# A change to a kernel

A Trainium2 kernel in Tile. Each change is traced through the code before it is run; then its result is given, and at the end why.

## The inputs

From the reference program:

~~~python
D_MODEL = 1024
BATCH = 1
SEQ = 512
DEPTH = 1
POOL_WINDOWS = (2, 4, 8, 16)
POOL_GROUPS = len(POOL_WINDOWS)
POOL_GROUP_DIM = D_MODEL // 16
POOL_WIDTH = POOL_GROUPS * POOL_GROUP_DIM
ATTN_PATTERNS = ((128, 1), (512, 4), (2048, 16))
N_ATTN_GROUPS = len(ATTN_PATTERNS)
HEAD_DIM = 64
HEADS_PER_GROUP = 4
N_ATTN_HEADS = N_ATTN_GROUPS * HEADS_PER_GROUP
ATTN_WIDTH = N_ATTN_HEADS * HEAD_DIM
ATTN_OUT_WIDTH = HEADS_PER_GROUP * HEAD_DIM
ROPE_THETA = 10000.0
BLOCK = 128
N_BRANCHES = 2
IN_WIDTH = POOL_WIDTH + 3 * ATTN_WIDTH + N_BRANCHES * D_MODEL
D_FF = ((8 * D_MODEL // 3 + 255) // 256) * 256
N_MOD = 9
EPS = 1e-6
DEPTH_2 = 2
N_MIXERS = 2
N_CONV_LAYERS = (DEPTH_2 + N_MIXERS - 1) // N_MIXERS
N_ATTN_LAYERS = DEPTH_2 // N_MIXERS
CONV_WIDTH = 3
N_HEADS = 16
KV_LATENT = 128
N_IDX_HEADS = 8
IDX_DIM = 64
TOPK_MAX = 256
Q_BLOCK = 128
ATTN_IN_WIDTH = N_HEADS * KV_LATENT + KV_LATENT + N_IDX_HEADS * IDX_DIM + IDX_DIM + N_IDX_HEADS
N_BUCKETS = 32
def setup_inputs(seed=0):
    out = dict(first_inputs(seed))
    for name, value in second_inputs(seed + 1).items():
        if name != "x":
            out[name + "_2"] = value
    return out
def setup_inputs(seed=0):
    import zlib
    import numpy as np
    out = dict(_drawn_inputs(seed))
    spreads = {}
    factors = {'g_norm_ffn1': 4.297,
     'g_norm_mix': 4.205,
     'pool_scale': 2.729,
     'g_norm_ffn2': 4.483,
     'kv_norm_g_2': 8.0,
     'kidx_ln_g_2': 8.0,
     'kidx_ln_b_2': 8.0,
     'router_bg_2': 6.78,
     'router_be_2': 8.0}
    for name, (base, spread) in spreads.items():
        noise = np.random.default_rng([zlib.crc32(name.encode()), seed]).standard_normal(out[name].shape)
        drawn = base * np.exp(spread * noise) if base else spread * noise
        out[name] = __import__('jax').numpy.asarray(drawn.astype(out[name].dtype))
    for name, factor in factors.items():
        out[name] = (out[name] * factor).astype(out[name].dtype)
    return out
~~~

## The kernel

This version passes the check below. Parts that the changes do not touch are left out, as marked.

~~~python
import math
from contextlib import ExitStack
import numpy as np
import concourse.bass as bass
import concourse.tile as tile
from concourse import mybir
FT = mybir.dt.float32
FR = mybir.dt.float32r
BF = mybir.dt.bfloat16
I32 = mybir.dt.int32
U32 = mybir.dt.uint32
AF = mybir.ActivationFunctionType
OP = mybir.AluOpType
AX = mybir.AxisListType
PSUM = bass.MemoryType.PSUM
T, D, DFF = 512, 1024, 2816
P = 128
NT = T // P
KD = D // P
KF = DFF // P
WC = 2048
EPS = 1e-6
LN_EPS = 1e-5
# ... lines 24 to 135 left out
def _consts():
    idn = np.eye(P, dtype=np.float32)
# ... lines 138 to 163 left out
class K:
    def __init__(self, tc, ap, out, ctx):
# ... lines 166 to 168 left out
        self.sb = ctx.enter_context(tc.tile_pool(name="sb", bufs=1))
        self.dram = ctx.enter_context(tc.tile_pool(name="dram", bufs=1, space=bass.MemoryType.DRAM))
        self.ps = ctx.enter_context(tc.tile_pool(name="ps", bufs=8, space=PSUM))
# ... lines 172 to 207 left out
    def split(self, h, l, f, eng=None):
        nc = self.nc
        nc.scalar.activation(h, f, AF.Copy)
        (eng or nc.vector).tensor_sub(l, f, h.bitcast(FT))
# ... lines 212 to 233 left out
    def bank(self, dt=FT, n=512, name="bank"):
        return self.ps.tile([P, n], dt, name=name, tag="bank")
    def w8(self, name, dt=FT):
        return self.sb.tile([P, WC], dt, name=name, tag="w8", bufs=20)
# ... lines 238 to 240 left out
    def c4(self, name, dt=FT):
        return self.sb.tile([P, D], dt, name=name, tag="c4", bufs=9)
# ... lines 243 to 248 left out
    def ada_next(self):
        _, u, q = self.plan[self.wi]
        st = self.ada_st
# ... lines 252 to 265 left out
        for kk in range(2):
            k = 2 * q + kk
            for j in range(4):
                self.nc.tensor.matmul(st["ps"][32 * j:32 * j + 32, :256], self.cond[:, k, :],
                                      f[:, kk, 256 * j:256 * j + 256], start=(k == 0), stop=(k == KD - 1),
                                      tile_position=(0, 32 * j))
# ... lines 272 to 305 left out
    def rsqrt(self, r, v):
        nc = self.nc
        n = v.shape[1]
        a = self.sb.tile([P, 4], FT, name="rsq_a", bufs=2)[:, :n]
        nc.vector.tensor_scalar(r.bitcast(I32), v.bitcast(I32), -0.5, 519526879.0, op0=OP.mult, op1=OP.add)
        for _ in range(3):
            if n == 1:
                nc.vector.scalar_tensor_tensor(a, r, r, v, op0=OP.mult, op1=OP.mult)
            else:
                nc.vector.tensor_mul(a, r, r)
                nc.vector.tensor_mul(a, a, v)
            nc.vector.scalar_tensor_tensor(r, a, 1.5, r, op0=OP.add, op1=OP.mult)
# ... lines 318 to 334 left out
    def to_uT(self, xn, m, u):
# ... lines 336 to 338 left out
        for hh in range(2):
# ... lines 340 to 343 left out
            for c in range(4):
                d = 4 * hh + c
                nc.scalar.activation(uf[:, d, :], b[:, c * P:(c + 1) * P], AF.Identity,
                                     bias=self.mod[:, 3 * u, d:d + 1], scale=self.mod[:, 3 * u + 1, d:d + 1])
# ... lines 348 to 356 left out
        for hh in range(2):
# ... lines 358 to 413 left out
    def ffn(self, ka, kb, after, hooks={}):
# ... lines 415 to 422 left out
        for j in range(KF):
# ... lines 424 to 450 left out
            at = quad[j % 4]
# ... lines 452 to 513 left out
        pt = [self.sb.tile([P, NT, W], FT, name="pool%d" % i, tag="c4", bufs=9) for i in range(3)]
# ... lines 515 to 518 left out
        add = nc.gpsimd.tensor_add
# ... lines 520 to 578 left out
    def att_score(self, hp, r):
        nc = self.nc
        s = slice(r * P, (r + 1) * P)
        st = dict(hp=hp, r=r, g0=[], P=[])
        g12 = self.bank()
        for x in range(2):
            b = self.bank()
            nc.tensor.matmul(b, self.qkv[hp][x][:, s], self.qkv[hp][2], start=True, stop=True)
            for g in (1, 2):
                at = (2 * x + g - 1) * P
# ... lines 589 to 604 left out
    def att_trans(self, st):
# ... lines 606 to 608 left out
        for x in range(2):
            b = self.bank()
            for c in range(4):
                nc.tensor.transpose(b[:, c * P:(c + 1) * P], st["P"][x][:, c * P:(c + 1) * P], self.idn)
            for c in (4, 5):
                at = (2 * x + c - 4) * P
                nc.tensor.transpose(b12[:, at:at + P], st["P"][x][:, c * P:(c + 1) * P], self.idn)
            nc.scalar.activation(st["T"][x][:, :4], b.rearrange("p (c t) -> p c t", c=4), AF.Copy)
        for x in range(2):
            nc.vector.tensor_copy(st["T"][x][:, 4:], b12[:, 256 * x:256 * x + 256].rearrange("p (c t) -> p c t", c=2))
# ... lines 619 to 626 left out
                nc.tensor.matmul(o[64 * x:64 * x + 64, :P], v[:, kt * P + 64 * x:kt * P + 64 * x + 64], st["T"][x][:, c],
                                 start=(c == 0), stop=(c == 5), tile_position=(0, 64 * x))
# ... lines 629 to 638 left out
        nc.scalar.activation(t, o, AF.Tanh, scale=0.5)
# ... lines 640 to 727 left out
    def ln_stats(self, st, x, c):
        self.nc.vector.bn_stats(st[:, c], x[:, 512 * c:512 * c + 512])
    def ln_scale(self, st, x):
        nc = self.nc
        mv = self.sb.tile([P, 2], FT, name="bnmv", bufs=2)
        r = self.sb.tile([P, 1], FT, name="rstd", bufs=2)
        nc.vector.bn_aggr(mv, st)
        nc.vector.tensor_scalar(mv[:, 1:2], mv[:, 1:2], -0.5, -0.5 * LN_EPS, op0=OP.mult, op1=OP.add)
        self.rsqrt(r, mv[:, 1:2])
        nc.vector.tensor_scalar(x, x, mv[:, 0:1], r, op0=OP.subtract, op1=OP.mult)
    def layer_norm(self, x, g, b):
        st = self.sb.tile([P, 2, 6], FT, name="bnst", bufs=2)
# ... lines 740 to 744 left out
    def norm_split(self, m):
        if m % 2 == 0:
            self.xt = self.w8("xh", FR), self.w8("xl", FR)
        self.x[m] = [t[:, D * (m % 2):D * (m % 2) + D] for t in self.xt]
        self.split(*self.x[m], self.h[m], self.nc.gpsimd)
    def residual(self):
# ... lines 751 to 754 left out
        hb = [self.w8("h") for _ in range(2)]
        for m in range(NT):
            self.h[m] = h = hb[m // 2][:, D * (m % 2):D * (m % 2) + D]
# ... lines 758 to 760 left out
    def conv_chunk(self, d, cp, hp, bp, g):
# ... lines 762 to 770 left out
        nc.scalar.activation(y, u[:, :, 1:], AF.Copy, scale=k[2])
# ... lines 772 to 778 left out
        self.split(*(x.rearrange("p (i r) -> p r i", r=NT) for x in g), y)
    def evac_alpha(self, m, hf, bank):
        c = slice(hf * 512, hf * 512 + 512)
        self.nc.vector.scalar_tensor_tensor(self.h[m][:, c], self.h[m][:, c], ALPHA, bank, op0=OP.mult, op1=OP.add)
        if hf == 0:
            self.st[m] = self.sb.tile([P, 2, 6], FT, name="bnst", bufs=2)
        self.ln_stats(self.st[m], self.h[m], hf)
    def conv(self):
# ... lines 787 to 789 left out
        for i, (n, d) in enumerate(CONV):
# ... lines 791 to 793 left out
            if n == "b":
                if d % 2 == 0:
                    q = self.quad("gc", FR)
                g = q[2 * (d % 2):2 * (d % 2) + 2]
                gs.append(g)
# ... lines 799 to 809 left out
    def dsa_bias_in(self):
        t = self.c4("bk")
        self.bk = t[:32, :NU], t[:32, NU:NU + 16], t[:16, 512:512 + NU]
        self.nc.scalar.dma_start(self.bk[0], self.ap["bkt"])
        self.nc.scalar.dma_start(self.bk[1], self.ap["rel"])
    def dsa_bias(self):
        nc = self.nc
        bk, rl, g = self.bk
        b = self.bank()
        nc.tensor.matmul(b[:16, :NU], rl, bk, start=True, stop=True)
# ... lines 820 to 823 left out
    def dsa_bias_load(self):
        nc = self.nc
        self.bias = []
        for i in range(2):
            t = self.w8("bias").rearrange("p (h j) -> p h j", h=8)
            for h in range(8):
                o = self.bd[8 * i + h:8 * i + h + 1, 127:127 + P * (NU - 1)].rearrange("o (p u) -> (o p) u", u=NU - 1)
                nc.gpsimd.dma_start(t[:, h], o[:, :256])
                self.bias.append(t[:, h])
    def dsa_keys(self, o_kv, o_ki):
# ... lines 834 to 839 left out
        kt = self.sb.tile([P, 2 * P + 16], FT, name="kvg", tag="lg", bufs=1)
# ... lines 841 to 844 left out
        mv = kt[:, 2 * P + 8:].rearrange("p (r a) -> p r a", a=2)
# ... lines 846 to 849 left out
        self.widx = self.sb.tile([P, NT, 8], FT, name="widx", bufs=1)
        def norms():
            b, b2 = self.bank(), self.bank()
            for r in range(NT):
                nc.tensor.transpose(b2[:, r * P:(r + 1) * P], ki[:, r * P:(r + 1) * P], self.idn)
            for r in range(NT):
                nc.tensor.transpose(b[:, r * P:(r + 1) * P], kv[:, r * P:(r + 1) * P], self.idn)
            bv = b2.rearrange("p (r c) -> p r c", r=NT)
            st = self.sb.tile([P, NT, 6], FT, name="kst", bufs=1)
            for r in range(NT):
                v.bn_stats(st[:, r], bv[:, r, :64])
                v.bn_aggr(mv[:, r], st[:, r])
            v.tensor_scalar(sm[:, 0], mv[:, :, 1], -0.5, -0.5 * LN_EPS, op0=OP.mult, op1=OP.add)
            self.rsqrt(sm[:, 1], sm[:, 0])
# ... lines 864 to 866 left out
            v.tensor_tensor(k, bv[:, :, :64], bc(mv[:, :, 0], 1), op=OP.subtract)
# ... lines 868 to 877 left out
            self.rsqrt(sm[:, 1], sm[:, 0])
# ... lines 879 to 881 left out
        def index_keys():
            kt = self.c4("kidxT")
            self.kidx = kt[:, :T], kt[:, T:]
            for x in range(2):
                b = self.bank()
                for r in range(NT):
                    nc.tensor.transpose(b[:, r * P:(r + 1) * P], kp[:, r, x], self.idn)
                nc.scalar.activation(self.kidx[x], b, AF.Copy)
        def latents():
            b = self.bank()
            for r in range(NT):
                nc.tensor.transpose(b[:, r * P:(r + 1) * P], self.ckv[:, r], self.idn)
            nc.scalar.activation(self.ckvT, b, AF.Copy)
        return [norms, lambda: None, index_keys, latents]
    def dsa_index(self, b, acc):
        nc = self.nc
        n = P * (b + 1)
        for h in range(8):
# ... lines 900 to 904 left out
            nc.scalar.activation(s, p[:, :n], AF.Relu, scale=0.125)
# ... lines 906 to 911 left out
    def dsa_topk(self, b, acc, mask):
        nc = self.nc
        TAKEN = -3e38
        for i in range(16):
            mx = self.sb.tile([P, 8], FT, name="mx8", bufs=2)
# ... lines 917 to 919 left out
    def dsa_probs(self, g, b):
# ... lines 921 to 924 left out
        mx = self.sb.tile([P, 5, 2], FT, name="dmx", bufs=4)
        bk = []
        for hh in range(2):
# ... lines 928 to 930 left out
            bk.append(s[:, n * (hh % 2) if b < 2 else 0:][:, :n])
            nc.tensor.matmul(bk[hh], self.idb, self.dmask[b], start=True, stop=False)
            nc.tensor.matmul(bk[hh], self.q[h][:, b * P:(b + 1) * P], self.ckvT[:, :n], start=False, stop=True)
        for hh in range(2):
            if n0:
                v.tensor_reduce(mx[:, 0, hh:hh + 1], bk[hh][:, :n0], AX.X, OP.max)
            v.tensor_tensor_reduce(p[:, hh, n0:n], bk[hh][:, n0:n], self.bias[2 * g + hh][:, 256 - (n - n0):], 1.0,
                                   mx[:, 0, hh:hh + 1] if n0 else NEG, OP.add, OP.max, mx[:, 1, hh:hh + 1])
        v.tensor_scalar(mx[:, 2], mx[:, 1], -1.0, None, op0=OP.mult)
        def exps():
            for hh in range(2):
                m = mx[:, 2, hh:hh + 1]
                if n0:
                    nc.scalar.activation(p[:, hh, :n0], bk[hh][:, :n0], AF.Exp, bias=m, accum_out=mx[:, 4, hh:hh + 1])
                nc.scalar.activation(p[:, hh, n0:n], p[:, hh, n0:n], AF.Exp, bias=m, accum_out=mx[:, 3, hh:hh + 1])
        def scale():
# ... lines 947 to 951 left out
        return p, scale, exps
    def dsa_trans(self, b, p):
        nc = self.nc
        pt = self.c4("dpT")
        for c in range(0, b + 1, 2):
            t = self.bank()
            n = min(2, b + 1 - c)
            for i in range(2 * n):
                nc.tensor.transpose(t[:, i * P:(i + 1) * P], p[:, i % 2, (c + i // 2) * P:(c + i // 2 + 1) * P], self.idn)
# ... lines 961 to 966 left out
    def dsa_pv(self, g, b, pt):
# ... lines 968 to 971 left out
        s, h = slice(b * P, (b + 1) * P), slice(2 * (g % 2), 2 * (g % 2) + 2)
        self.split(self.oh[g // 2][:, h, s], self.ol[g // 2][:, h, s], o.rearrange("p (h t) -> p h t", h=2))
    def dsa(self):
# ... lines 975 to 987 left out
        mk = self.sb.tile([P, 10 * P], BF, name="dmask", tag="c4", bufs=9)
# ... lines 989 to 991 left out
        def qchunk():
# ... lines 993 to 996 left out
            nc.scalar.activation(self.qq[h % 4], p, AF.Copy, scale=float(P ** -0.5))
            self.q.append(self.qq[h % 4])
# ... lines 999 to 1005 left out
        self.oh, self.ol = [], []
# ... lines 1007 to 1009 left out
        for i in range(n + 5):
            if i < n:
                g, b = units[i]
                if i % 8 == 0:
                    self.oh.append(self.w8("oh", FR).rearrange("p (h t) -> p h t", h=4))
                    self.ol.append(self.w8("ol", FR).rearrange("p (h t) -> p h t", h=4))
# ... lines 1016 to 1036 left out
        self.out_proj(8, "ao", lambda k: (self.oh[k // 4][:, k % 4], self.ol[k // 4][:, k % 4]), self.evac_alpha, after)
    def route_load(self, l):
# ... lines 1039 to 1041 left out
        self.rb = self.sb.tile([P, 72], FT, name="rb", bufs=1)
        nc.scalar.dma_start(self.rb, self.ap["rb"][l:l + 1].to_broadcast([P, 72]))
    def route_start(self, l):
# ... lines 1045 to 1053 left out
        def t(name, shape, dt=FT):
            return self.sb.tile([P] + shape, dt, name="r_" + name, bufs=1)
        self.r = dict(sc=self.sb.tile([P, 272], FT, name="r_sc", tag="lg", bufs=1), mx=t("mx", [NT, 2, 8]),
                      ix=t("ix", [NT, 2, 8], U32), oh=t("oh", [NT, 2, 64], BF), ov=t("ov", [NT, 2], BF),
                      ex=t("ex", [NT, 2]), no=t("no", [NT, 2]), ng=t("ng", [NT, 2]),
                      at=t("at", [NT, 2]))
        self.tokf, self.gtab, self.nover = t("tokf", [17]), t("gtab", [32]), t("nover", [1], I32)
        self.poh = self.c4("poh", FR)
        self.gbk, self.later = {}, []
    def route_logits(self, m):
# ... lines 1064 to 1071 left out
        f = self.sb.tile([P, 12], FT, name="r_f", bufs=2)
# ... lines 1073 to 1082 left out
        nc.scalar.activation(f[:, :8], lg[:, :8], AF.Exp, bias=f[:, 9:10], accum_out=r["ex"][:, m, 0:1])
        nc.scalar.activation(r["ex"][:, m, 1:2], mx[:, 1, 1:2], AF.Exp, bias=f[:, 10:11])
    def route_pair(self, l, m0):
        nc, v, r = self.nc, self.nc.vector, self.r
        ms = slice(m0, m0 + 2)
        def t(name, shape, dt=FT):
            return self.sb.tile([P] + shape, dt, name="r_" + name, bufs=2)
# ... lines 1090 to 1092 left out
        oh, ov = r["oh"][:, ms].rearrange("p m k e -> p (m k) e"), r["ov"][:, ms].rearrange(f4)
        sm = t("sm", [15, 4])
        e, G, b, base, dsh, q, pos, col, df, rk, tk, g0, gate, thr, cd = (sm[:, i] for i in range(15))
        g2 = gate.rearrange("p (m k) -> p m k", k=2)
        no, at = r["no"][:, ms].rearrange(f4), r["at"][:, ms].rearrange(f4)
        def count(at, n, x):
            for i in range(2):
                o = at[:, n * i:n * i + n]
                first = True
                for m in range(m0 + i + 1):
                    for k in range(2):
                        nc.tensor.matmul(o, self.upb if m == m0 + i else self.oneb, x(m, k),
                                         start=first, stop=(m == m0 + i and k == 1))
                        first = False
        def positions():
            ei = r["ix"][:, ms, 1, :2]
            v.tensor_copy(e.rearrange("p (m k) -> p m k", k=2), ei)
            v.tensor_tensor(oh, self.iota[:, None, :64].to_broadcast([P, 4, 64]), bc(e, 64), op=OP.is_equal)
            ps = self.bank()
            count(ps, 64, lambda m, k: r["oh"][:, m, k])
# ... lines 1113 to 1116 left out
            v.tensor_scalar(at, e, 32.0, None, op0=OP.mult)
            v.scalar_tensor_tensor(base, G, -128.0, at, op0=OP.mult, op1=OP.add)
            v.tensor_scalar(col, G, -1.0, 16.0, op0=OP.mult, op1=OP.add)
            v.tensor_scalar(dsh, b, -64.0, 32.0, op0=OP.mult, op1=OP.add)
            v.scalar_tensor_tensor(q, G, 2.0, b, op0=OP.mult, op1=OP.add)
            for i in range(4):
                v.tensor_tensor_reduce(st_j[:, 64 * i:64 * i + 64], oh[:, i], ps[:, 64 * (i // 2):64 * (i // 2) + 64],
                                       1.0, 0.0, OP.mult, OP.add, pos[:, i:i + 1])
            v.tensor_scalar(ov, pos, 32.0, None, op0=OP.is_ge)
            v.tensor_add(at, at, pos)
            v.scalar_tensor_tensor(at, ov, 4096.0, at, op0=OP.mult, op1=OP.add)
            self.pick(0, 0, range(m0, m0 + 2))
            v.tensor_sub(df, dsh, pos)
            v.tensor_add(base, base, pos)
            d2, ov2 = df.rearrange("p (m k) -> p m k", k=2), r["ov"][:, ms]
# ... lines 1132 to 1134 left out
            v.tensor_add(col, col, G)
            v.tensor_mul(cd, dsh, ov)
            v.scalar_tensor_tensor(cd, col, 128.0, cd, op0=OP.mult, op1=OP.subtract)
        st_j = r["sc"]
        def ranks():
            ps = self.bank()
            count(ps, 1, lambda m, k: r["ov"][:, m, k:k + 1])
            if m0 == 2:
# ... lines 1143 to 1150 left out
            v.tensor_add(at, cd, base)
            self.pick(16, 1, range(m0, m0 + 2))
            if m0 == 2:
# ... lines 1154 to 1157 left out
        def tables():
# ... lines 1159 to 1163 left out
            for k in range(2):
                v.tensor_scalar(tk.rearrange("p (m k) -> p m k", k=2)[:, :, k],
                                self.tok[:, NT + m0:NT + m0 + 2], -4096.0, None, op0=OP.add)
            v.tensor_mul(c17, c17, bc(tk, 17))
            v.tensor_mul(no, no, ov)
            ex = r["ex"][:, ms]
# ... lines 1170 to 1175 left out
            v.tensor_mul(r["ng"][:, ms].rearrange(f4), no, gate)
            self.adds += [(ohp[:, i], rhs[:, i]) for i in range(4)]
        def fill():
            tb = self.bank()[:, :49]
            for i, (a, b) in enumerate(self.adds):
# ... lines 1181 to 1183 left out
        def left():
            g = self.c4("go")
            v.tensor_mul(g[:, :512].rearrange("p (a e) -> p a e", a=8), r["oh"].rearrange("p m k e -> p (m k) e"),
# ... lines 1187 to 1191 left out
            n = self.sb.tile([P, 1], FT, name="r_n", bufs=1)
# ... lines 1193 to 1196 left out
        if m0 == 0:
            self.adds = []
        self.later += [tables] if m0 == 0 else [tables, fill, left]
        return [positions, ranks]
    def first_rows(self, i, m0):
        if m0 == 0:
            self.gbk[i] = [self.bank() for _ in range(2)]
        for hf in range(2):
            self.picked(i, hf, self.gbk[i][hf], range(m0, m0 + 2))
    def rows_in(self, l):
        self.xTs = [self.c4("xT%d" % i).rearrange("p (k s x j) -> p k s x j", k=4, s=2, x=4) for i in range(2)]
        g = [self.rows(self.gbk[i]) for i in range(2)]
        for i in range(2):
            self.trans(l, g[i], i == 1)
        self.nc.scalar.activation(self.sb.tile([P, 1], FT, name="r_s", bufs=1), self.one1, AF.Silu)
    def rows(self, bk):
        g = self.c4("gx")
        self.nc.scalar.activation(g[:, :512], bk[0], AF.Copy)
        self.nc.vector.tensor_copy(g[:, 512:], bk[1])
        return g
    def trans(self, l, g, shared=False):
        nc, xT = self.nc, self.xTs
        scale, shift = self.lnT[:, 2 * l], self.lnT[:, 2 * l + 1]
        for hh in range(2):
            bk = self.bank()
            for c in range(4):
                d = 4 * hh + c
                nc.tensor.transpose(bk[:, c * P:(c + 1) * P], g[:, d * P:(d + 1) * P], self.idn)
            for c in range(4):
                d = 4 * hh + c
                i = bk[:, c * P:(c + 1) * P].rearrange("p (s x j) -> p s x j", s=2, x=2)
                o = xT[hh][:, c, :, 1:3] if shared else xT[hh][:, c, :, 0::3]
                if hh == 0:
                    nc.scalar.activation(o, i, AF.Identity, bias=shift[:, d:d + 1], scale=scale[:, d:d + 1])
                else:
                    nc.vector.tensor_scalar(o, i, scale[:, d:d + 1], shift[:, d:d + 1], op0=OP.mult, op1=OP.add)
    def pick(self, c, i, ms):
        v, at = self.nc.vector, self.r["at"]
        d, ms = at, list(ms)
        if c:
            d = self.sb.tile([P, NT, 2], FT, name="r_d", bufs=2)
            v.tensor_scalar(d[:, ms[0]:ms[-1] + 1], at[:, ms[0]:ms[-1] + 1], -128.0 * c, None, op0=OP.add)
        for m in ms:
# ... lines 1240 to 1242 left out
    def picked(self, i, hf, o, ms):
        for m in ms:
            for j in range(2):
                self.nc.tensor.matmul(o, self.poh[:, T * i + P * m:T * i + P * m + P], self.x[m][j][:, 512 * hf:512 * hf + 512],
# ... lines 1247 to 1259 left out
    def transpose_rows(self, x, to=None, act=False):
        nc = self.nc
        if to is None:
            t = self.c4("xT").rearrange("p (k t) -> p k t", k=KD)
            to = [t[:, :4], t[:, 4:]]
        for hh in range(2):
            b = self.bank()
            for c in range(4):
                d = 4 * hh + c
                nc.tensor.transpose(b[:, c * P:(c + 1) * P], x[:, d * P:(d + 1) * P], self.idn)
# ... lines 1270 to 1274 left out
        return lambda k: to[k // 4][:, k % 4]
    def ex_pump(self, l, upto):
        while len(self.exw) < min(upto, 192):
            c, i = divmod(len(self.exw), 6)
            e, i = 4 * (c // 2) + c % 2 + 2 * (i % 2), i // 2
            t = self.w8("ex%d" % i)
            self.nc.sync.dma_start(t, self.ap["ex"][l, e, i])
            self.exw.append(t)
    def moe(self, l):
        nc = self.nc
# ... lines 1285 to 1319 stand in the diff
                    self.picked(1 - G % 2, hf, bk[hf], range(NT))
                gx = self.rows(bk)
            h = self.bank()
            for k in range(KD):
                for s in range(2):
                    w = self.exw[6 * c + 2 * (k // 4) + s].rearrange("p (k n) -> p k n", k=4)
                    nc.tensor.matmul(h[64 * s:64 * s + 64], xT[k // 4][:, k % 4, s, 2 * b:2 * b + 2].rearrange("p x j -> p (x j)"), w[:, k % 4],
                                     start=(k == 0), stop=(k == KD - 1), tile_position=(0, 64 * s))
            if c == 0:
                self.later.pop(0)()
            t = self.c4("eh")
            sl, ac, hT = t[:, :256], t[:, 256:512], t[:, 512:768].rearrange("p (f t) -> p f t", f=2)
            nc.scalar.activation(sl, h[:, :256], AF.Silu)
# ... lines 1333 to 1371 stand in the diff
                            skip_runtime_bounds_check_because="a count of at most 2T")
        with tc.If(rv > 0):
            g = self.w8("ovg")
            go, x, tmp = g[:, :256].rearrange("p (r e) -> p r e", r=NT), g[:, 256:1280], g[:, 1280:]
            nc.sync.dma_start(go, self.god.rearrange("(r i) e -> i r e", r=NT))
            xt = [self.w8("ovx%d" % i).rearrange("p (k t) -> p k t", k=4) for i in range(2)]
            for b in range(NT):
                nc.vector.tensor_add(x, *(y.bitcast(FT) for y in self.x[b]))
                for hh in range(2):
                    bk = self.bank()
                    for c in range(4):
                        d = 4 * hh + c
                        nc.tensor.transpose(bk[:, c * P:(c + 1) * P], x[:, d * P:(d + 1) * P], self.idn)
                    for c in range(4):
                        d = 4 * hh + c
                        nc.scalar.activation(xt[hh][:, c, b * P:(b + 1) * P], bk[:, c * P:(c + 1) * P], AF.Identity,
                                             bias=self.lnT[:, 2 * l + 1, d:d + 1], scale=self.lnT[:, 2 * l, d:d + 1])
            with tc.For_i(0, 64, 1) as e:
                w = []
                for i in range(3):
                    t = self.w8("ovw%d" % i)
                    nc.sync.dma_start(t, self.ap["ex"][l, bass.ds(e, 1), i].rearrange("o p n -> (o p) n"))
                    w.append(t)
                for b in range(NT):
                    h = self.bank()
                    for k in range(KD):
                        nc.tensor.matmul(h, xt[k // 4][:, k % 4, b * P:(b + 1) * P],
                                         w[k // 4][:, 512 * (k % 4):512 * (k % 4) + 512], start=(k == 0), stop=(k == KD - 1))
                    sl, ac, hT = tmp[:, :256], tmp[:, 256:512], tmp[:, 512:].rearrange("p (f t) -> p f t", f=2)
                    nc.scalar.activation(sl, h[:, :256], AF.Silu)
                    nc.vector.tensor_mul(ac, sl, h[:, 256:])
                    nc.vector.tensor_scalar(ac, ac, go[:, b, bass.ds(e, 1)], None, op0=OP.mult)
                    p = self.bank()
                    for f in range(2):
                        nc.tensor.transpose(p[:, f * P:(f + 1) * P], ac[:, f * P:(f + 1) * P], self.idn)
                    nc.scalar.activation(hT, p[:, :256].rearrange("p (f t) -> p f t", f=2), AF.Copy)
                    for hf in range(2):
                        y = self.bank()
                        for f in range(2):
                            nc.tensor.matmul(y, hT[:, f], w[2][:, f * D + 512 * hf:f * D + 512 * hf + 512],
# ... lines 1412 to 1436 stand in the diff
            o = self.c4("xo")
            nc.gpsimd.tensor_mul(o, self.h[m], g)
            nc.gpsimd.tensor_add(o, o, b)
            nc.gpsimd.dma_start(self.hd[m], o)
        def turn(m):
            u = uf[m] = self.c4("uf").rearrange("p (k t) -> p k t", k=KD)
            s = slice(m * P, (m + 1) * P)
            for hh in range(2):
                bk = self.bank()
                for c in range(4):
                    d = 4 * hh + c
                    nc.tensor.transpose(bk[:, c * P:(c + 1) * P], self.h[m][:, d * P:(d + 1) * P], self.idn)
                for c in range(4):
                    d = 4 * hh + c
                    x = bk[:, c * P:(c + 1) * P]
                    if hh == 0:
                        nc.scalar.activation(u[:, d], x, AF.Identity, bias=shift[:, d:d + 1], scale=scale[:, d:d + 1])
                    else:
                        nc.vector.tensor_scalar(u[:, d], x, scale[:, d:d + 1], shift[:, d:d + 1], op0=OP.mult, op1=OP.add)
            for hh in range(2):
                nc.scalar.activation(self.uT[hh][:, :, s], u[:, 4 * hh:4 * hh + 4], AF.Copy)
        def rest(m):
# ... lines 1459 to 1471 stand in the diff
            rest(2)
# ... lines 1473 to 1495 stand in the diff
            self.nc.tensor.matmul(b, self.idn, self.idn[:, None, :].to_broadcast([P, 4, P]), start=True, stop=True)
    def run(self, stop=None):
        nc, ap = self.nc, self.ap
        cond = self.cst.tile([P, KD], FT, name="condT")
        nc.scalar.dma_start(cond, ap["cT"])
        self.h = {m: self.c4("h") for m in range(NT)}
        self._load(0)
        for m in range(NT):
            nc.sync.dma_start(self.h[m], ap["x"].rearrange("(i r) d -> i r d", r=NT)[:, m])
        self._load(3)
        self._load(8)
        cst = self.cst.tile([P, 2 * P + 9], FT, name="consts")
        self.idn = cst[:, :P]
# ... lines 1509 to 1512 left out
        strip = self.w8("strip32")[:, :9 * P]
# ... lines 1514 to 1533 left out
        nc.vector.tensor_copy(self.idb, self.idn)
# ... lines 1535 to 1539 left out
        self.cond = self.w8("cond32")[:, :KD * 32].rearrange("p (k i) -> p k i", k=KD)
        nc.vector.tensor_copy(self.cond, cs[:, :, None].to_broadcast([P, KD, 32]))
        self.ss, self.st = {}, {}
        self.tail, self.blk_o, self.tail_at = [], [], 6
        xT = [self.w8("xT0").rearrange("p (k t) -> p k t", k=4) for _ in range(2)]
        ss = self.sb.tile([P, 2, NT], FT, name="ss4", bufs=1)
# ... lines 1546 to 1548 left out
        nc.vector.tensor_scalar(ss[:, 0], ss[:, 0], -0.5 / D, -0.5 * EPS, op0=OP.mult, op1=OP.add)
        self.rsqrt(ss[:, 1], ss[:, 0])
        xn = []
        for m in range(NT):
            xn.append(self.c4("xn"))
            nc.vector.tensor_scalar(xn[m], self.h[m], ss[:, 1, m:m + 1], None, op0=OP.mult)
        for m in range(NT):
            for hh in range(2):
                b = self.bank()
                for c in range(4):
                    d = 4 * hh + c
                    nc.tensor.transpose(b[:, c * P:(c + 1) * P], xn[m][:, d * P:(d + 1) * P], self.idn)
                nc.scalar.activation(xT[hh][:, :, m * P:(m + 1) * P], b.rearrange("p (k t) -> p k t", k=4), AF.Copy)
        self.new_uT()
        for _ in range(2):
            for _ in range(4):
                self.ada_next()
            self.ada_flush()
        for k in range(KD):
# ... lines 1568 to 1570 left out
            nc.scalar.activation(x, x, AF.Identity, bias=self.mod[:, 0, k:k + 1], scale=self.mod[:, 1, k:k + 1])
# ... lines 1572 to 1585 left out
                nc.vector.tensor_add(t, *[x.bitcast(FT) for x in self.u(k)])
                nc.sync.dma_start(self.out[:, k * T:(k + 1) * T], t)
        self.ffn("f1a", "f1b", after(1))
        if stop == "ffn1":
            return dump()
        self.mixer(after(2))
        if stop == "mix":
            return dump()
        self.x0d = self.dram.tile([T, D], FT, name="x0d")
        self.x = {}
        self.ffn("f2a", "f2b", self.after_final, {2: self.dsa_bias_in, 5: self.dsa_bias})
# ... lines 1597 to 1613 stand in the diff
def kernel(**inputs):
    import concourse.bacc as bacc
    from concourse.bass_utils import run_bass_kernel_spmd
    arrays = _pack({k: np.asarray(v) for k, v in inputs.items()})
    nc = bacc.Bacc("TRN2", target_bir_lowering=False, num_devices=1)
    aps = {n: nc.dram_tensor("in_" + n, a.shape, mybir.dt.from_np(a.dtype), kind="ExternalInput").ap()
           for n, a in arrays.items()}
    out = nc.dram_tensor("out", (T, D), FT, kind="ExternalOutput").ap()
    with tile.TileContext(nc) as tc:
        program(tc, aps, out)
    r = run_bass_kernel_spmd(nc, [{"in_" + n: a for n, a in arrays.items()}], core_ids=[0])
    return np.asarray(r.results[0]["out"]).reshape(1, T, D)
~~~

## The check

Each version is built for the chip and then run in the instruction-level simulator with its race detector on. The run must end, and the outputs must be finite and agree with the reference within bounds. A version can fail by a data race, a semaphore race, a deadlock, NaN or inf, wrong values, a read of memory that it has not written, or a refusal by the build. The simulator fills memory that was never written with NaN and refuses most reads of bytes that still belong to an earlier tile. Tile gives a tile its slot at its first write; tiles of one tag take their slots in the order in which the code first writes them, while other ready work may be reordered; a deadlock over slots is found when the kernel is built. The race detector takes semaphore waits and drains, with what follows from them, as order. Queue order serves between TensorE's matmuls and transposes, except in the row-tile case below; on another engine it does not order a compute instruction's write after an earlier compute instruction's read, whatever the distance. It also counts as data races, when nothing orders them, two engines on one PSUM bank and 32-partition quadrant, reads included; two matmuls from different row tiles of one tiling mode into one bank and quadrant; and two Pool instructions in which different Q7 cores both read or both write the same 16 partitions, the cores being counted from each operand's start partition. A wait on an engine's compute instruction covers its earlier compute instructions. Most reads of SBUF or PSUM bytes last written under another tensor's name are refused, padding included.

## Change 1, to the kernel above

~~~diff
--- before.py
+++ after.py
@@ -1285,35 +1285,33 @@
         self.exw = []
         self.ex_pump(l, 16)
         xT = self.xTs
-        def to_rows(c, ys, oh):
+        def one_hot(c, oh):
             for m in range(NT):
                 nc.vector.tensor_scalar(oh[:, m * P:(m + 1) * P], self.iota, float(P * m), self.tokf[:, c:c + 1],
                                         op0=OP.add, op1=OP.is_equal)
-            yh, yl = self.c4("yh", FR), self.c4("yl", FR)
-            for hf in range(2):
-                o = slice(512 * hf, 512 * hf + 512)
-                self.split(yh[:, o], yl[:, o], ys[hf])
-            return oh, yh, yl
-        def add_rows(parts, ms, st=None):
+        def half(y, hf, ys):
+            o = slice(512 * hf, 512 * hf + 512)
+            self.split(y[0][:, o], y[1][:, o], ys[hf])
+        def add_rows(part, ms):
+            oh, *y = part
             for m in ms:
                 for hf in range(2):
                     o = slice(512 * hf, 512 * hf + 512)
                     b = self.bank()
-                    n = 2 * len(parts)
-                    for i, (oh, *y) in enumerate(parts):
-                        for j in range(2):
-                            nc.tensor.matmul(b, oh[:, m * P:(m + 1) * P], y[j][:, o], start=(i + j == 0),
-                                             stop=(2 * i + j == n - 1))
+                    for j in range(2):
+                        nc.tensor.matmul(b, oh[:, m * P:(m + 1) * P], y[j][:, o], start=(j == 0), stop=(j == 1))
                     nc.vector.tensor_add(self.h[m][:, o], self.h[m][:, o], b)
-                    if st is not None:
-                        nc.vector.bn_stats(st[:, m, hf], self.h[m][:, o])
         ysh = [self.bank() for _ in range(2)]
         part = None
         for c in range(32):
             G, b = divmod(c, 2)
+            end = c == 31
             self.ex_pump(l, 6 * c + 14)
             if c == 1:
                 self.later.pop(0)()
+            if end:
+                self.overflow(l)
+                hs = self.h_split()
             if b == 1 and G < 15:
                 bk = [self.bank(), self.bank()]
                 for hf in range(2):
@@ -1333,39 +1331,78 @@
             nc.vector.scalar_tensor_tensor(ac, sl, self.gtab[:, c:c + 1], h[:, 256:], op0=OP.mult, op1=OP.mult)
             if b == 0 and G < 15:
                 self.pick(G + 1, 1 - G % 2, range(NT))
-            if b == 1 and G < 15:
+            if end:
+                rows = {}
+                for m, hf in ((0, 0), (1, 0), (0, 1)):
+                    rows[m, hf] = self.row_start(hs, m, hf)
+                oh = self.c4("oh", FR)
+                for i in range(2):
+                    one_hot(15 + i, oh[:, T * i:T * i + T])
+            elif b == 1:
                 self.trans(l, gx)
             elif part:
-                add_rows([part], [2 * b])
+                add_rows(part, [0] if G < 15 else [0, 1])
             p = self.bank()
             for f in range(2):
                 nc.tensor.transpose(p[:, f * P:(f + 1) * P], ac[:, f * P:(f + 1) * P], self.idn)
             nc.scalar.activation(hT, p[:, :256].rearrange("p (f t) -> p f t", f=2), AF.Copy)
             if c == 1:
                 self.residual()
-            if part:
-                add_rows([part], [1] if b == 0 else [2, 3] if G < 15 else [3])
+            if part and not end:
+                add_rows(part, [2, 3] if c > 29 or b == 1 else [1])
             if b == 0:
                 ys = [self.bank() for _ in range(2)]
-            for f in range(2):
+            for f, hf in ((0, 0), (1, 0), (0, 1), (1, 1)) if end else ((0, 0), (0, 1), (1, 0), (1, 1)):
+                for s in range(2):
+                    w = self.exw[6 * c + 4 + s].rearrange("p (f n) -> p f n", f=2)
+                    for o, at, st, sp in ((ys, 2 * s + b, f == 0, f == 1),
+                                          (ysh, 2 * s + 1 - b, G == 0 and f == 0, G == 15 and f == 1)):
+                        nc.tensor.matmul(o[hf][32 * at:32 * at + 32], hT[:, f, 32 * at:32 * at + 32],
+                                         w[:, f, 512 * hf:512 * hf + 512], start=st, stop=sp,
+                                         tile_position=(0, 32 * at))
+            if b == 1 and not end:
+                oh = self.c4("oh", FR)
+                one_hot(G, oh[:, :T])
+                y = self.c4("yh", FR), self.c4("yl", FR)
                 for hf in range(2):
-                    for s in range(2):
-                        w = self.exw[6 * c + 4 + s].rearrange("p (f n) -> p f n", f=2)
-                        for o, at, st, sp in ((ys, 2 * s + b, f == 0, f == 1),
-                                              (ysh, 2 * s + 1 - b, G == 0 and f == 0, G == 15 and f == 1)):
-                            nc.tensor.matmul(o[hf][32 * at:32 * at + 32], hT[:, f, 32 * at:32 * at + 32],
-                                             w[:, f, 512 * hf:512 * hf + 512], start=st, stop=sp,
-                                             tile_position=(0, 32 * at))
-            if b == 1:
-                oh = self.c4("oh", FR)
-                part = to_rows(G, ys, oh[:, :T])
-        parts = [part, to_rows(16, ysh, oh[:, T:])]
+                    half(y, hf, ys)
+                part = oh[:, :T], *y
+        rows[1, 1] = self.row_start(hs, 1, 1)
+        y = [(self.c4("yh", FR), self.c4("yl", FR)) for _ in range(2)]
+        for hf in range(2):
+            for i in range(2):
+                half(y[i], hf, (ys, ysh)[i])
         if l == 0:
             self.limit = len(self.plan)
             self._split(self.wi, nc.gpsimd)
         self.lst = self.sb.tile([P, NT, 2, 6], FT, name="bnst2", bufs=1)
         self.warm(3)
-        add_rows(parts, range(NT), self.lst)
+        def row_end(m, hf):
+            if m > 1:
+                rows[m, hf] = self.row_start(hs, m, hf)
+            o = slice(512 * hf, 512 * hf + 512)
+            for i in range(2):
+                for j in range(2):
+                    nc.tensor.matmul(rows[m, hf], oh[:, T * i + P * m:T * i + P * m + P], y[i][j][:, o], start=False,
+                                     stop=(i + j == 2))
+            nc.vector.bn_stats(self.lst[:, m, hf], rows[m, hf])
+        return rows, row_end
+    def h_split(self):
+        nc = self.nc
+        idr = self.c4("idr", FR)[:, :P]
+        nc.vector.tensor_copy(idr, self.idn)
+        hs = []
+        for i in range(2):
+            t = self.w8("hh", FR), self.w8("hl", FR)
+            for m in (2 * i, 2 * i + 1):
+                hs.append([x[:, D * (m % 2):D * (m % 2) + D] for x in t])
+                self.split(*hs[m], self.h[m], nc.gpsimd)
+        return idr, hs
+    def row_start(self, hs, m, hf):
+        b = self.bank()
+        for j in range(2):
+            self.nc.tensor.matmul(b, hs[0], hs[1][m][j][:, 512 * hf:512 * hf + 512], start=(j == 0), stop=False)
+        return b
     def overflow(self, l):
         nc, tc = self.nc, self.tc
         rv = nc.values_load(self.nover[:1, :1], min_val=0, max_val=2 * T,
@@ -1412,25 +1449,24 @@
                                              start=(f == 0), stop=(f == 1))
                         c = slice(512 * hf, 512 * hf + 512)
                         nc.vector.tensor_add(self.h[b][:, c], self.h[b][:, c], y)
-            for b in range(NT):
-                for c in range(2):
-                    nc.vector.bn_stats(self.lst[:, b, c], self.h[b][:, 512 * c:512 * c + 512])
-    def final_norms(self):
+    def final_norms(self, m0):
         v = self.nc.vector
-        mv = self.sb.tile([P, NT, 2], FT, name="bnmv2", bufs=1)
-        r = self.sb.tile([P, NT], FT, name="rstd2", bufs=1)
-        var = self.sb.tile([P, NT], FT, name="bnvar2", bufs=1)
-        for m in range(NT):
-            v.bn_aggr(mv[:, m], self.lst[:, m])
-        v.tensor_scalar(var, mv[:, :, 1], -0.5, -0.5 * LN_EPS, op0=OP.mult, op1=OP.add)
-        self.rsqrt(r, var)
-        return mv, r
-    def next_rows(self):
+        mv = self.sb.tile([P, 2, 2], FT, name="bnmv2", bufs=2)
+        r = self.sb.tile([P, 2], FT, name="rstd2", bufs=2)
+        var = self.sb.tile([P, 2], FT, name="bnvar2", bufs=2)
+        a = self.sb.tile([P, 4], FT, name="rsq_a", bufs=2)[:, :2]
+        steps = [lambda i=i: v.bn_aggr(mv[:, i], self.lst[:, m0 + i]) for i in range(2)]
+        steps += [lambda: v.tensor_scalar(var, mv[:, :, 1], -0.5, -0.5 * LN_EPS, op0=OP.mult, op1=OP.add),
+                  lambda: v.tensor_scalar(r.bitcast(I32), var.bitcast(I32), -0.5, 519526879.0, op0=OP.mult, op1=OP.add)]
+        for _ in range(3):
+            steps += [lambda: v.tensor_mul(a, r, r), lambda: v.tensor_mul(a, a, var),
+                      lambda: v.scalar_tensor_tensor(r, a, 1.5, r, op0=OP.add, op1=OP.mult)]
+        return mv, r, steps
+    def next_rows(self, rows, row_end):
         nc = self.nc
         g, b = self.row(3), self.row(4)
         self.new_uT()
         self.hd = self.dram.tile([NT, P, D], FT, name="hspill2")
-        mv, r = self.final_norms()
         scale, shift = self.lnT[:, 4], self.lnT[:, 5]
         uf = {}
         def store(m):
@@ -1459,13 +1495,25 @@
             s = slice(m * P, (m + 1) * P)
             for hh in range(2):
                 nc.vector.tensor_sub(self.uT[2 + hh][:, :, s], uf[m][:, 4 * hh:4 * hh + 4], self.uT[hh][:, :, s].bitcast(FT))
-        for m in range(NT):
-            x = self.h[m]
-            nc.vector.tensor_scalar(x, x, mv[:, m, 0:1], r[:, m:m + 1], op0=OP.subtract, op1=OP.mult)
+        def norm(m0, steps, mv, r):
+            for x in steps:
+                x()
+            for m in (m0, m0 + 1):
+                for hf in range(2):
+                    nc.vector.tensor_scalar(self.h[m][:, 512 * hf:512 * hf + 512], rows[m, hf], mv[:, m - m0, 0:1],
+                                            r[:, m - m0:m - m0 + 1], op0=OP.subtract, op1=OP.mult)
+        for m, hf in ((0, 0), (1, 0), (0, 1), (1, 1)):
+            row_end(m, hf)
+        mv, r, steps = self.final_norms(0)
+        norm(0, steps, mv, r)
+        for m, hf in ((2, 0), (2, 1), (3, 0), (3, 1)):
+            row_end(m, hf)
         turn(0)
         turn(1)
         rest(0)
         rest(1)
+        mv2, r2, steps2 = self.final_norms(2)
+        norm(2, steps2, mv2, r2)
         def others():
             turn(2)
             turn(3)
@@ -1473,23 +1521,57 @@
             rest(3)
         self.tail, self.tail_at = [others], 1
         self.stores = [lambda m=m: store(m) for m in range(NT)]
-    def last_rows(self):
+    def last_rows(self, rows, row_end):
         nc = self.nc
         v = nc.vector
         g, b = self.row(7), self.row(8)
-        mv, r = self.final_norms()
+        def store(m, hf):
+            o = slice(512 * hf, 512 * hf + 512)
+            nc.sync.dma_start(self.out[m * P:(m + 1) * P, o], self.h[m][:, o])
+        def one(m, hf, mv):
+            o = slice(512 * hf, 512 * hf + 512)
+            v.scalar_tensor_tensor(self.h[m][:, o], rows[m, hf], mv[:, m % 2, 0:1], g[:, o], op0=OP.subtract, op1=OP.mult)
+        def two(m, hf, r):
+            o = slice(512 * hf, 512 * hf + 512)
+            x = self.h[m][:, o]
+            v.scalar_tensor_tensor(x, x, r[:, m % 2:m % 2 + 1], b[:, o], op0=OP.mult, op1=OP.add)
+            store(m, hf)
+        for m, hf in ((0, 0), (1, 0), (0, 1), (1, 1)):
+            row_end(m, hf)
+        mv, r, steps = self.final_norms(0)
+        for i, x in enumerate(steps):
+            x()
+            if i == 1:
+                one(1, 0, mv)
+            if i == 4:
+                row_end(2, 0)
+            if i == 7:
+                one(1, 1, mv)
+            if i == 9:
+                row_end(2, 1)
         nm = self.sb.tile([P, 1], FT, name="bnnm", bufs=1)
         v.scalar_tensor_tensor(nm, mv[:, 0, 0:1], -1.0, r[:, 0:1], op0=OP.mult, op1=OP.mult)
-        for m in range(NT):
-            x = self.h[m]
-            if m == 0:
-                nc.scalar.activation(x, x, AF.Identity, bias=nm, scale=r[:, 0:1])
-                nc.gpsimd.tensor_mul(x, x, g)
-                nc.gpsimd.tensor_add(x, x, b)
-            else:
-                v.scalar_tensor_tensor(x, x, mv[:, m, 0:1], g, op0=OP.subtract, op1=OP.mult)
-                v.scalar_tensor_tensor(x, x, r[:, m:m + 1], b, op0=OP.mult, op1=OP.add)
-            nc.sync.dma_start(self.out[m * P:(m + 1) * P], x)
+        for hf in range(2):
+            o = slice(512 * hf, 512 * hf + 512)
+            x = self.h[0][:, o]
+            nc.scalar.activation(x, rows[0, hf], AF.Identity, bias=nm, scale=r[:, 0:1])
+            nc.gpsimd.tensor_mul(x, x, g[:, o])
+            nc.gpsimd.tensor_add(x, x, b[:, o])
+        row_end(3, 0)
+        two(1, 0, r)
+        row_end(3, 1)
+        mv2, r2, steps = self.final_norms(2)
+        for i, x in enumerate(steps):
+            x()
+            if i == 1:
+                two(1, 1, r)
+            if i in (3, 5, 7, 9):
+                one(2 + (i - 3) // 4, (i - 3) // 2 % 2, mv2)
+        for hf in range(2):
+            store(0, hf)
+        for m in (2, 3):
+            for hf in range(2):
+                two(m, hf, r2)
     def warm(self, n):
         b = self.bank()
         for _ in range(n):
@@ -1597,17 +1679,14 @@
         if stop == "fb":
             return dump()
         self.conv()
-        self.moe(0)
-        self.overflow(0)
+        ends = self.moe(0)
         if stop == "moe1":
             for m in range(NT):
                 nc.sync.dma_start(self.out[:, m * D:(m + 1) * D], self.h[m])
             return
-        self.next_rows()
+        self.next_rows(*ends)
         self.dsa()
-        self.moe(1)
-        self.overflow(1)
-        self.last_rows()
+        self.last_rows(*self.moe(1))
 def program(tc, ap, out, stop=None):
     with ExitStack() as ctx:
         K(tc, ap, out, ctx).run(stop)
~~~

### Trace

1. Hunks in order.
- moe head: `to_rows` splits into `one_hot` and `half`; `add_rows` takes one part and loses `bn_stats`.
- Trip c = 31 (`end`): `overflow(l)` and `h_split()` now run inside the loop. `h_split` adds one c4 tile `idr` and four w8 tiles `hh`/`hl`.
- `row_start` opens a bank per (m, hf) and feeds h through `idr` matmuls. Three open in trip 31, one after the loop, four in `row_end`.
- The `add_rows` schedule changes for c = 30; `trans` now runs under `elif b == 1`.
- After the loop: four c4 tiles `y`, `warm(3)`, and `row_end`, which closes each group and runs `bn_stats` on PSUM.
- `overflow` loses its `bn_stats`; `final_norms(m0)` works per pair of rows with bufs=2.
- `next_rows` and `last_rows` read `rows[m, hf]` from PSUM. Among the tags touched: bank (8), w8 (20), c4 (9).

2. Are all expert parts added once? Part G is made at c = 2G+1. For G < 14: c = 2G+2 adds [0] then [1], c = 2G+3 adds [2, 3]. Part 14 is made at c = 29; at c = 30, `[0] if G < 15 else [0, 1]` gives [0, 1] and `c > 29` gives [2, 3]. All four rows are in h before `overflow` and `h_split` at c = 31. Part 15 and the shared part use `one_hot(15 + i, ...)`, columns 15 and 16 of `tokf` [17], matching `y[0]` from ys and `y[1]` from ysh. `trans(l, gx)` at odd c up to 29 has G at most 14, where gx is set. The sum is complete.

3. Accumulation flags. `row_start` has `start=(j == 0)` in its own bank; `row_end` has `start=False` and `stop` at i = j = 1. No other group starts in that bank. The Trainium skill, PSUM — Partial Sum Buffer, says a matmul without the first flag adds where an earlier matmul set the bit, and `row_start` writes all 128 partitions and 512 columns. In the reordered end loop, hf = 0: f = 0 starts ys at quadrants 1 and 3, while ysh at quadrants 0 and 2 continues; ys quadrants 0 and 2 were written at c = 30 and the clear is per quadrant. Flags hold.

4. Do banks run out in trip 31? Live at entry: ysh (2), ys (2, from c = 30). First writes in code order: the overflow banks (transient, 4 free), `h`, rows (0,0), (1,0), (0,1), `p`. That makes 4 + 1 + 3 = 8 before `p`. `h` is last read by the Silu and by `scalar_tensor_tensor(ac, ...)`, both traced before the row starts, so `p` takes its slot: 8. `rows[1, 1]` takes the slot of `p` after the copy into `hT`: 8. `warm` needs a ninth; ys and ysh free as `half` splits them, and those splits need c4 slots and no bank. `row_end` for the first four rows comes after `warm` and needs no new bank. No cycle here.

5. Banks in `next_rows`. After the halves, four rows are live and four slots free, `warm` passing through one. `row_end` for m = 2, 3 takes four; `norm(0, ...)` frees rows 0 and 1 without needing a bank. `turn(0)` and `turn(1)` cycle through those four. Rows 2 and 3 free at `norm(2, ...)`, which needs only `self.lst` from `row_end`. In `last_rows` the peak is also 4 + 4 = 8, with no further bank asked for. The count fits exactly.

6. Do c4 slots suffice? At c = 31 live: `xTs` (2), `poh` (last pick at c = 28, last `picked` at c = 29, so free), `idr`, `eh`, `oh`: 5. The part-14 tiles free at c = 30. After the `h` matmuls xT frees, after the down matmuls `eh` frees. Then `idr`, `oh`, four `y`: 6. `row(3)`, `row(4)` add two if they are c4 (left out): 8. `uf[0]` is the ninth; `uf[1]` waits for `idr`, `oh` or `y`, which free after the m = 3 `row_end` matmuls, and those do not need `uf`. The earlier code held oh, four y tiles and the same rows, so growth is one tile that frees in time.

7. Do w8 slots suffice, with the If inside the loop? `ex_pump(l, 6 * 31 + 14)` caps at 192; c = 30 already reached it. Live at the If: exw 186..191 (6), `hb` (2), `xh`/`xl` (4, read by `overflow`): 12. The block adds `ovg`, two `ovx`, three `ovw`: 18 of 20. After it `hh`/`hl` add 4 while x and the overflow tiles free: 6 + 2 + 4 = 12. For l = 0 the weight prefetch under `self.limit` is left out, as is `new_uT`. The printed tiles fit; two spare slots at the If.

8. Are the overflow inputs ready at c = 31? `nover` and `god` come from `left`. `later` pops at c = 0 and c = 1, as before; `residual` at c = 1 makes h. The overflow addition into h commutes with the additions of parts 15 and 16. The dropped `bn_stats` are replaced by those in `row_end`, which see the full sum whether or not the If is taken. `self.lst` is no longer named inside `overflow`, so its later creation is harmless.

9. New operands. `idr` is FR, written by `tensor_copy(idr, self.idn)` on columns 0..127, the only ones read. `hh`/`hl` are written by `split` with GpSimd: `self.h[m]` and the outputs are SBUF, all starting at partition 0, so each Q7 core stays on its own partitions. `half` uses the default VectorE for PSUM sources. `bn_stats` takes one PSUM input of 512 fp32, one bank. `one` has a PSUM tensor, an SBUF tensor `g[:, o]` and an SBUF pointer scalar: one PSUM input, the limit the Trainium skill, PSUM — Partial Sum Buffer, gives. In `last_rows` the GpSimd lines touch only `x`, `g`, `b` in SBUF. Every operand is legal.

10. Two engines on one bank. ScalarE reads `rows[0, hf]` with `bias=nm`, which VectorE computes after `bn_stats` of that bank, so the wait on `nm` covers it. VectorE's `one` reads other banks. The writes to `self.h[m]` follow the `h_split` reads through the chain split, `row_start`, `row_end`, `bn_stats`.

11. Small tiles and indices. `lst[:, m0 + i]` is written in both halves before `bn_aggr`: (0,0), (1,0), (0,1), (1,1) first; (2,0), (2,1), (3,0), (3,1) before `final_norms(2)`. Steps number 2 + 2 + 9 = 13. `one` at i = 3, 5, 7, 9 gives (2,0), (2,1), (3,0), (3,1); `mv[:, m % 2]` picks 1 for m = 1 and 0, 1 for m = 2, 3. `two(1, 1, r)` uses the first `r` while `r2` lives in the second buffer. Lambdas close over per-call tiles. Stores: (1,0), (1,1), (0,0), (0,1), then rows 2 and 3; all eight halves.

12. Forecast. No fault is found in the printed lines. The riskiest new access is the bank demand in trip 31, closed by `ac` being computed from `h` before `p` needs the slot, and by `half` freeing ys before `warm`. Remaining risk is a slot deadlock at the If or in the w8 prefetch whose lines are left out. The version is expected to pass.

Verdict before the run: it passes the check (chance of passing: 66 in 100).

### Result

The version deadlocked.

~~~text
DeadlockException: Deadlock detected!
Tile bank_11903 (needed by I-11897, BassTileConditionalBlock from kernel.py::1410) is waiting for a slot of tag 'bank' (without tag= or offset=, a tile's tag is its name) of pool 'ps' (bufs=8); only 4 of that tag's slots are held (by bank_11872, bank_11873, bank_8848, bank_8849), but this control-flow block can't start until as many are free as its body uses.
If the tiles on a line above must be live at the same time, raise bufs= for their tag or give some of them another tag.
  line 1701, in kernel: with tile.TileContext(nc) as tc:
~~~

## Trying a fix

The block I-11897 (`kernel.py::1410`) is `with tc.If(rv > 0)`, which the change moved into trip c = 31. The message gives its demand on tag 'bank' as not met: 4 of 8 slots are held by `bank_8848`, `bank_8849` (likely `ysh`) and `bank_11872`, `bank_11873` (likely the `ys` of c = 30). All four wait for the down matmuls of c = 31, which stand after the block, so they never free first. The body names 8 banks for the transposes, and 4 × (`h`, `p`, two `y`) = 16 in the loop. Step 4 called these transient and took four free slots as enough, but a block starts only with its whole demand free. `self.overflow(l)` before the last matmuls set it off. The repair must cap the demand at four; two tiles reused throughout do so and keep the early `h_split`.

~~~diff
--- before.py
+++ after.py
@@ -1413,8 +1413,9 @@
             nc.sync.dma_start(go, self.god.rearrange("(r i) e -> i r e", r=NT))
             xt = [self.w8("ovx%d" % i).rearrange("p (k t) -> p k t", k=4) for i in range(2)]
+            ob = [self.bank() for _ in range(2)]
             for b in range(NT):
                 nc.vector.tensor_add(x, *(y.bitcast(FT) for y in self.x[b]))
                 for hh in range(2):
-                    bk = self.bank()
+                    bk = ob[hh]
                     for c in range(4):
                         d = 4 * hh + c
@@ -1431,5 +1432,5 @@
                     w.append(t)
                 for b in range(NT):
-                    h = self.bank()
+                    h = ob[0]
                     for k in range(KD):
                         nc.tensor.matmul(h, xt[k // 4][:, k % 4, b * P:(b + 1) * P],
@@ -1439,10 +1440,10 @@
                     nc.vector.tensor_mul(ac, sl, h[:, 256:])
                     nc.vector.tensor_scalar(ac, ac, go[:, b, bass.ds(e, 1)], None, op0=OP.mult)
-                    p = self.bank()
+                    p = ob[1]
                     for f in range(2):
                         nc.tensor.transpose(p[:, f * P:(f + 1) * P], ac[:, f * P:(f + 1) * P], self.idn)
                     nc.scalar.activation(hT, p[:, :256].rearrange("p (f t) -> p f t", f=2), AF.Copy)
                     for hf in range(2):
-                        y = self.bank()
+                        y = ob[hf]
                         for f in range(2):
                             nc.tensor.matmul(y, hT[:, f], w[2][:, f * D + 512 * hf:f * D + 512 * hf + 512],
~~~

The block now asks for two banks while four are free. Both tiles are first written before the inner loop, and each rewrite is by TensorE after the tracked reads: `h` before `y` in `ob[0]`, `p` before `y` in `ob[1]`. Afterwards the peak of trip 31 stays at eight. In w8 the block needs 12 + 6 = 18 of 20. What remains is a second fault hidden by the first, in slots taken by left-out lines or in a race around the moved block. Chance of passing: 74 in 100.

The patched version passed the check.

The run confirms that two reused banks let the block start, and shows no second fault; the patched version was not run on a chip. The patch cures the fault for the check, whose build had stopped, and keeps the whole change. It gives up rotation over more banks inside the block. "The repair must cap the demand at four" is too strong: calling `overflow` after the `half` splits, with the row starts after it, would free banks too, but would lose the early `h_split`.

## Why change 1 failed

The message states the deciding rule: a control-flow block cannot start until as many slots of a tag are free as its body uses. The kernel before the change built with the same `self.bank()` calls in the body, so the demand was at most the tag's 8 slots. What protected it was the place of the call: `overflow` ran after `moe`, when `ys` and `ysh` had been split and no later row bank was open. Reuse of the two tiles inside the block is ordered by Tile, which makes each rewrite wait for the earlier reads.

On a chip. The build stops while the instructions are being ordered, so no program exists and nothing reaches a chip.

The trace in hindsight. Step 4 went wrong at "the overflow banks (transient, 4 free)". It assumed that banks inside the If rotate through the free slots as in straight-line code, and never counted the `self.bank()` calls in the body. Step 7 did add up the block's whole demand for w8 (18 of 20); the same count for tag `bank` gives 8 + 16 = 24 tiles, enough to use all 8 slots. Both the calls and the moved `self.overflow(l)` were printed.

"No cycle here" is therefore false. Step 12 named the right place, "a slot deadlock at the If", but did not tie it to the bank tag. Its claim that the bank demand in trip 31 is "closed" is false as well: the order of `ac` and `p` and the freeing of `ys` come after the block and do not help it start. The bank counts of steps 4 and 5 for the lines after the block stand unchanged in the patched version, which passed.

To carry over. When a change leaves tiles of a tag live across a control-flow block, by moving the block or by keeping the tiles longer, count for every tag the slots that the block's body newly takes, which are at most the tag's `bufs` however many tiles it creates. Compare them with the slots that the tiles live across the block leave; the block does not start until its body's demand for new slots is free.
